# A change to a kernel

A Trainium2 kernel in Tile. Each change is traced through the code before it is run; then its result is given, and at the end why.

## The inputs

From the reference program:

~~~python
D_MODEL = 1024
BATCH = 1
SEQ = 512
DEPTH = 2
GRID_W = 64
CTX_LEN = 256
HEAD_DIM = 64
GROUP_WIDTH = D_MODEL // 4
MIX_WIDTH = 4 * GROUP_WIDTH
S5_WIDTH = GROUP_WIDTH
S5_CH = 16
S5_GROUPS = S5_WIDTH // S5_CH
S5_STATE = 64
NA_HEADS = GROUP_WIDTH // HEAD_DIM
NA_KR = 8
NA_KC = 16
GQA_Q_HEADS = GROUP_WIDTH // HEAD_DIM
GQA_KV_HEADS = max(GQA_Q_HEADS // 2, 1)
GQA_GROUP = GQA_Q_HEADS // GQA_KV_HEADS
GQA_BLOCK = 128
LRU_WIDTH = GROUP_WIDTH
LRU_BLOCKS = GROUP_WIDTH // HEAD_DIM
LRU_BLOCK_DIM = LRU_WIDTH // LRU_BLOCKS
LRU_CONV = 4
LRU_C = 8.0
D_FF = ((8 * D_MODEL // 3 + 127) // 128) * 128
FFN_RES = 0.5
ROPE_BASE = 10000.0
EPS = 1e-6
N_MOD = 9
IN_SPLITS = (S5_WIDTH,
             NA_HEADS * HEAD_DIM, NA_HEADS * HEAD_DIM, NA_HEADS * HEAD_DIM,
             GQA_Q_HEADS * HEAD_DIM, GQA_KV_HEADS * HEAD_DIM, GQA_KV_HEADS * HEAD_DIM,
             LRU_WIDTH, LRU_WIDTH)
IN_COLS = sum(IN_SPLITS)
~~~

The reference program's inputs, by name, type and shape:

~~~text
x: float32 [1, 512, 1024]
c: float32 [1, 1024]
ctx: float32 [1, 256, 1024]
c_ctx: float32 [1024]
w_ada: float32 [2, 1024, 9216]
b_ada: float32 [2, 9216]
g_ffn1: float32 [2, 1024]
w_ffn1_in: float32 [2, 1024, 5632]
w_ffn1_out: float32 [2, 2816, 1024]
g_mix: float32 [2, 1024]
w_in: float32 [2, 1024, 2048]
w_out: float32 [2, 1024, 1024]
s5_lambda_re: float32 [2, 2, 16, 64]
s5_lambda_im: float32 [2, 2, 16, 64]
s5_log_step: float32 [2, 2, 16]
s5_b_re: float32 [2, 2, 16, 64, 16]
s5_b_im: float32 [2, 2, 16, 64, 16]
s5_c_re: float32 [2, 2, 16, 16, 64]
s5_c_im: float32 [2, 2, 16, 16, 64]
s5_d: float32 [2, 256]
s5_w_glu: float32 [2, 256, 256]
na_rpb: float32 [2, 4, 15, 31]
gqa_q_norm: float32 [2, 64]
gqa_k_norm: float32 [2, 64]
lru_conv_w: float32 [2, 4, 256]
lru_conv_b: float32 [2, 256]
lru_w_a: float32 [2, 2, 4, 64, 64]
lru_b_a: float32 [2, 2, 256]
lru_w_x: float32 [2, 2, 4, 64, 64]
lru_b_x: float32 [2, 2, 256]
lru_lambda: float32 [2, 2, 256]
g_ffn2: float32 [2, 1024]
w_ffn2_in: float32 [2, 1024, 5632]
w_ffn2_out: float32 [2, 2816, 1024]
g_final: float32 [1024]
~~~

## The kernel

This version passes the check below. Parts that the changes do not touch are left out, as marked.

~~~python
import math
from contextlib import ExitStack, contextmanager
import numpy as np
import concourse.bass as bass
import concourse.tile as tile
from concourse import mybir
from concourse._compat import with_exitstack
F32 = mybir.dt.float32
F32R = mybir.dt.float32r
AF = mybir.ActivationFunctionType
ALU = mybir.AluOpType
P = 128
D = 1024
NT = D // P
TL = 512
TC = 256
TT = TL + TC
# ... lines 18 to 28 left out
class Net:
    def __init__(self, ctx, tc, A, out):
# ... lines 31 to 33 left out
        self.const = ent(tc.tile_pool(name="const", bufs=1))
        self.small = ent(tc.tile_pool(name="small", bufs=4))
        self.wraw = ent(tc.tile_pool(name="wraw", bufs=3))
        self.wb = ent(tc.tile_pool(name="wb", bufs=2))
        self.psb = ent(tc.tile_pool(name="psb", bufs=2, space=bass.MemoryType.PSUM))
        self.psm = ent(tc.tile_pool(name="psm", bufs=2, space=bass.MemoryType.PSUM))
        self.pool = ent(tc.tile_pool(name="p", bufs=1))
        self.dram = ent(tc.tile_pool(name="dram", bufs=1, space=bass.MemoryType.DRAM))
        self.uid = 0
    def t(self, tag, dt=F32):
        return self.pool.tile([P, TT + 2], dt, name=self.nm(tag), tag=tag, bufs=SLOTS[tag])
    def bank(self, name, tag="psm"):
        return self.psm.tile([P, 512], F32, name=self.nm(name), tag=tag)
    def nm(self, s):
        self.uid += 1
        return f"{s}_{self.uid}"
    def setup(self):
# ... lines 51 to 61 left out
        self.cos, self.sin = (c.tile([P, TL], F32, name=x) for x in ("cos", "sin"))
# ... lines 63 to 74 left out
        for i, f in enumerate(scale):
            f(0)
            for j in range(6 * i, 6 * i + 6):
                if j < 12:
                    raws[j // 6].append(self.load_rows(j % 6, j // 6))
# ... lines 80 to 111 left out
    def load_vectors(self, l, names=None):
        nc, A = self.nc, self.A
        pk = self.small.tile([P, TT], F32, name=self.nm("pack"), tag="sq", bufs=2)[:, :P]
        if l < 2:
            q = nc.scalar if l == 0 and names == self.FIRST else nc.sync
            r0 = n = 0 if names == self.FIRST else self.row0[self.ROWS[2][0]]
            for name, r in names:
                src = A[name][l]
                if len(src.shape) == 2:
# ... lines 121 to 123 left out
            if names == self.REST:
                for i, name in enumerate(("gqa_q_norm", "gqa_k_norm")):
                    for hh in range(2):
                        q.dma_start(pk[n - r0 + i:n - r0 + i + 1, hh * 64:hh * 64 + 64], A[name][l][None, :])
# ... lines 128 to 133 left out
        ps = self.bank("pv", "pst")
# ... lines 135 to 145 left out
        src = self.A["x"][0, t * P:(t + 1) * P, :] if t < 4 else self.A["ctx"][0, (t - 4) * P:(t - 3) * P, :]
        self.nc.sync.dma_start(raw[:, :512], src[:, b * 512:(b + 1) * 512])
        return raw
    def transpose_rows(self, raws):
        nc = self.nc
        self.h = []
        for j in range(NT):
# ... lines 153 to 157 left out
            (nc.vector.tensor_copy if j % 2 else nc.scalar.copy)(h[:, :TT], ps[:, :TT])
            self.h.append(h)
# ... lines 160 to 167 left out
    def ada_first(self, q0, groups, tags):
        nc = self.nc
        st, kg = {}, groups // 2
        def rows(k0, part=None):
            src = self.A["w_ada"][0, :, q0 * 512:q0 * 512 + 1024].rearrange("(k p) c -> p k c", p=P)
            for k in range(k0, k0 + 2) if part != 1 else ():
                for q in range(2):
                    st[k, q] = self.t(tags[2 * k + q])[:, :512]
                    nc.sync.dma_start(st[k, q], src[:, k, q * 512:(q + 1) * 512])
            if part == 0:
                return
            if k0 == 0:
                st["ps"] = self.bank("pa")
            ps = st["ps"]
            for k in range(k0, k0 + 2):
                for q in range(2):
                    o = 32 * (q * kg + k % kg)
                    nc.tensor.matmul(ps[o:o + 2, :], lhsT=self.s2[:, k, :], rhs=st[k, q], start=(k < kg), stop=(k >= NT - kg))
            if k0 + 2 == NT:
                done()
        def done():
            ps, arow = st["ps"], self.t("z")[:, :512]
            nc.vector.memset(arow, 0.0)
            for q in range(groups):
                nc.scalar.copy(arow[32 * q:32 * q + 2, :], ps[32 * q:32 * q + 2, :])
            pt = self.bank("pt", "pst")
            for b in range(4):
                nc.tensor.transpose(pt[:, b * P:(b + 1) * P], arow[:, b * P:(b + 1) * P], self.ident)
            src = pt.rearrange("p (b q g r) -> p g q b r", b=4, g=kg, q=4 // kg)[:, :, :2, :, 0:2]
            self.ada_add(0, 4 * q0, [src[:, g] for g in range(kg)])
        return [lambda part=None, k=k: rows(k, part) for k in range(0, NT, 2)]
    def ada_add(self, l, c, parts):
        n = parts[0].shape[1] * parts[0].shape[2]
        out = self.mods[l][:, c:c + n, :].rearrange("p (q b) r -> p q b r", b=parts[0].shape[2])
        bias = self.col(l, "b_ada", c, n).rearrange("p (q b) -> p q b", b=parts[0].shape[2]).unsqueeze(3).to_broadcast(list(out.shape))
        for i, x in enumerate(parts):
            self.nc.vector.tensor_tensor(out, x, out if i else bias, ALU.add)
    def ada_steps(self, l, q, ring=None):
        nc = self.nc
        acc = []
        def rows(k0):
            raw = (ring() if ring else self.wraw).tile([P, 4, 512], F32, name=self.nm("wa"), tag="wraw")
            nc.sync.dma_start(raw, self.A["w_ada"][l, k0 * P:(k0 + 4) * P, q * 512:(q + 1) * 512].rearrange("(k p) c -> p k c", p=P))
            for k in range(4):
                for r in range(2):
                    s = self.s2[:, k0 + k, r:r + 1]
                    if k0 + k == 0:
                        acc.append(self.small.tile([P, TT], F32, name=self.nm("acc"), tag="sq", bufs=2)[:, :512])
# ... lines 216 to 218 left out
            if k0:
                done()
        def done():
            ps, arow = self.bank("pa")[:, :256], self.t("z")[:, :256]
            for i in range(4):
                nc.tensor.matmul(ps[32 * i:32 * i + 32], lhsT=self.ones.to_broadcast([P, 32]), rhs=acc[i // 2][:, i % 2 * 256:i % 2 * 256 + 256],
                                 start=True, stop=True)
            nc.scalar.copy(arow, ps)
            pt = self.bank("pt", "pst")[:, :256]
            for b in range(2):
                nc.tensor.transpose(pt[:, b * P:(b + 1) * P], arow[:, b * P:(b + 1) * P], self.ident)
            self.ada_add(l, 4 * q, [pt.rearrange("p (b r h x) -> p h b r x", b=2, r=2, h=2)[:, :, :, :, 0]])
        return [lambda k=k: rows(k) for k in (0, 4)]
    def gain_scale(self, l, gname, mi):
        gs = self.small.tile([P, NT, 2], F32, name=self.nm("gs"), tag="gs", bufs=2)
# ... lines 234 to 236 left out
    def gate(self, l, mi, f):
        gt = self.small.tile([P, NT, 2], F32, name=self.nm("gt"), tag="gt", bufs=2)
        self.nc.vector.tensor_scalar_mul(gt, self.mods[l][:, 8 * mi:8 * mi + 8, :], f)
        return gt
    def segs(self, nt):
        return ((0, TL, 0),) if nt == TL else ((0, TL, 0), (TL, TT, 1))
    def hg_shift(self, j, l, mi):
        h, lo = self.hg[j]
        sh = self.mods[l][:, 8 * mi + j, :]
        self.nc.scalar.copy(h[:, 0:2], sh)
        self.nc.vector.tensor_sub(lo[:, 0:2], sh, h[:, 0:2].bitcast(F32))
    def hg_tile(self, j, l, mi, gs, nt):
# ... lines 249 to 252 left out
        self.hg.append((h, lo))
# ... lines 254 to 261 left out
    def sq_tile(self, j, nt, eng=None):
# ... lines 263 to 265 left out
        else:
            sq = self.small.tile([P, TT], F32, name=self.nm("sq"), tag="sq", bufs=2)
            nc.scalar.square(sq[:, :nt], self.h[j][:, :nt])
            (eng or nc.gpsimd).tensor_add(self.ssq[:, :nt], self.ssq[:, :nt], sq[:, :nt])
    def exp_small(self, pool, out, x):
        V, sh = self.nc.vector, list(out.shape)
        k, r, p = (pool.tile(sh, F32, name=self.nm(t), tag=t + str(sh[1]), bufs=1) for t in ("ex_k", "ex_r", "ex_p"))
        i = pool.tile(sh, mybir.dt.int32, name=self.nm("ex_i"), tag="ex_i" + str(sh[1]), bufs=1)
# ... lines 274 to 285 left out
    def rsqrt(self, r, src, scale):
        V, sh = self.nc.vector, list(r.shape)
        v, t = (self.small.tile([P, int(np.prod(sh[1:]))], F32, name=self.nm(x), tag=x + str(len(sh)), bufs=2) for x in ("rs_v", "rs_t"))
# ... lines 289 to 294 left out
        for _ in range(3):
# ... lines 296 to 298 left out
    def rms_factor(self, nt):
        nc = self.nc
        n = nt // P
        ps = self.bank("pr", "pst")
        for i in range(n):
            nc.tensor.matmul(ps[:, i:i + 1], lhsT=self.ssq[:, i * P:(i + 1) * P], rhs=self.ones, start=True, stop=True)
        r = self.small.tile([P, 8], F32, name=self.nm("r6"), tag="r6")
        self.rsqrt(r[:, :n], ps[:, :n], 1.0 / D)
        for b in range(0, n, 4):
            m = min(4, n - b)
            pb = self.bank("pb", "pst")
# ... lines 310 to 312 left out
            nc.scalar.copy(self.R[:, b * P:(b + m) * P], pb[:, :m * P])
    def wload(self, src, k0, kn, c0, cn=256, pool=None):
# ... lines 315 to 317 left out
    def wsplit(self, raw, kn, o):
# ... lines 319 to 321 left out
        nc.scalar.copy(hi[:, :kn], raw[:, :, o:o + P])
        nc.vector.tensor_sub(lo[:, :kn], raw[:, :, o:o + P], hi[:, :kn].bitcast(F32))
        return hi, lo
    def mm(self, chunks, w, xs, kn):
        nc = self.nc
        hi, lo = w
        for k in range(kn):
            xh, xl = xs(k)
            for i, (wt, xt) in enumerate(((hi, xl), (lo, xh), (hi, xh))):
                for dst, (a, b) in chunks:
                    nc.tensor.matmul(dst, lhsT=wt[:, k, :], rhs=xt[:, a:b], start=(k == 0 and i == 0),
# ... lines 333 to 336 left out
        ps = self.psb.tile([P, 1024], F32, name=self.nm("pi"), tag="psb")
# ... lines 338 to 341 left out
    def in_pair(self, wa, wb, nt, late):
        ps = [self.psb.tile([P, 1024], F32, name=self.nm("pi"), tag="psb") for _ in range(2)]
# ... lines 344 to 349 left out
    def ffn(self, l, w_in, w_out, gate, nt, finish, hooks=(), late=None, ring=None):
# ... lines 351 to 357 left out
        def ff_in(f):
# ... lines 359 to 365 left out
            else:
                pa = self.in_tile(self.wsplit(ra, NT, o), nt)
                if f == 0:
                    pb, pc = self.bank("pi"), self.bank("pi")
# ... lines 370 to 374 left out
            bc = self.small.tile([P, 2], F32, name=self.nm("bc"), tag="bc")
# ... lines 376 to 387 left out
            nc.scalar.copy(uh[:, :nt], tb[:, :nt])
# ... lines 389 to 392 left out
        for gi, fn in enumerate(FF):
# ... lines 394 to 406 left out
            for j in range(NT):
# ... lines 408 to 410 left out
                ps = self.psb.tile([P, 1024], F32, name=self.nm("po"), tag="psb")
                ch = tuple((ps[:, a:b], (a, b)) for a, b, _ in self.segs(nt))
# ... lines 413 to 424 left out
    def last_group(self, w_out, f0, fn, raw, ring, u, gate):
        self.tok = [[self.t("g")[:, :512] for _ in range(2)] for _ in range(4)]
        ws = []
        H = TL // 2
        for j in range(NT):
            if j and j % 2 == 0:
                raw = self.wload(w_out, f0, fn, j * P, pool=ring)
            ws.append(self.split_kept(raw, fn, j))
        for hf in range(2):
            c = slice(hf * H, hf * H + H)
            for j in range(NT):
                ps = self.bank("po")[:, :H] if j % 2 else self.psb.tile([P, 1024], F32, name=self.nm("po"), tag="psb")[:, :H]
# ... lines 437 to 445 left out
    def split_kept(self, raw, kn, j):
# ... lines 447 to 453 left out
        else:
            hi, lo = (self.t("g", F32R)[:, :kn * P].rearrange("p (k c) -> p k c", k=kn) for _ in range(2))
        src = raw[:, :, o:o + P]
        nc.scalar.copy(hi, src)
        nc.vector.tensor_sub(lo, src, hi.bitcast(F32))
        return hi, lo
    def final_tile(self, j, hf, c):
        nc, end = self.nc, j == NT - 1
        sq = self.ssq[:, c]
        if j:
            sq = self.small.tile([P, TT], F32, name=self.nm("sq"), tag="sq", bufs=2)[:, c]
        nc.scalar.square(sq, self.h[j][:, c])
        if j and not (end and hf):
            nc.gpsimd.tensor_add(self.ssq[:, c], self.ssq[:, c], sq)
        self.sq = sq
# ... lines 469 to 476 left out
        ps = self.bank("pf", "pst")
        for i in range(2):
            nc.tensor.transpose(ps[:, i * P:(i + 1) * P], hs[:, i * P:(i + 1) * P], self.ident)
        for i in range(2):
            (nc.scalar.copy if i or end or not hf else nc.vector.tensor_copy)(self.tok[2 * hf + i][j // 4][:, j % 4 * P:j % 4 * P + P],
                                                                    ps[:, i * P:(i + 1) * P])
    def sums(self, hf, c):
        nc = self.nc
        ps = self.bank("pr", "psm")
        for i in range(2):
            for k, t in enumerate((self.ssq[:, c], self.sq)[:hf + 1]):
                nc.tensor.matmul(ps[:, i:i + 1], lhsT=t[:, i * P:(i + 1) * P], rhs=self.ones, start=(k == 0), stop=(k == hf))
        self.r = self.small.tile([P, 8], F32, name=self.nm("r6"), tag="r6")
        self.rsqrt(self.r[:, :2], ps[:, :2], 1.0 / D)
    def final(self, hf):
        nc = self.nc
        for i in range(2):
            for b in range(2):
                t, o = self.tok[2 * hf + i][b], (2 * hf + i) * P
                if (i + b) % 2:
                    nc.scalar.activation(t, t, AF.Copy, scale=self.r[:, i:i + 1])
                else:
                    nc.vector.tensor_scalar_mul(t, t, self.r[:, i:i + 1])
                (nc.scalar if b and hf else nc.sync).dma_start(self.out[0, o:o + P, b * 512:(b + 1) * 512], t)
LOG2PI = 1.0 / (2.0 * math.pi)
PI_1 = 6.28125
PI_2 = 0.0019340515136718750
PI_3 = 2.0 * math.pi - PI_1 - PI_2
NC5 = 95
AHEAD = 2000
# ... lines 507 to 513 stand in the diff
class Mixer:
    def __init__(self, net, l, need_ctx):
        self.n, self.l, self.need_ctx = net, l, need_ctx
        self.nc, self.tc, self.A = net.nc, net.tc, net.A
        self.pin = net.tc.keep_in_program_order
        self.ntq = TT if need_ctx else TL
        self.Y = [None] * NT
        self.out = {}
        self.parts = {}
    def t(self, tag, dt=F32, w=TT):
        return self.n.t(tag, dt)[:, :w]
    def psb(self, name):
        return self.n.psb.tile([P, 1024], F32, name=self.n.nm(name), tag="psb")
    def small_t(self, w, tag, bufs=6):
        return self.n.small.tile([P, w], F32, name=self.n.nm(tag), tag=tag, bufs=bufs)
    def unit_t(self, tag, bufs=3):
        return self.X.tile([P, TT], F32, name=self.n.nm(tag), tag=tag, bufs=bufs)
    def run(self, w_in, w_out, gate, finish):
        n, nt = self.n, self.ntq
        self.w_in = w_in
        n.park()
        side = self.beside()
        for i, (jt, m, tag, way) in enumerate(self.TILES):
            if i % 2 == 0:
                with self.tc.high_priority(offset=AHEAD):
                    raw = n.wload(self.w_in, 0, NT, (jt - jt % 2) * P)
            with self.tc.high_priority(offset=AHEAD):
# ... lines 541 to 544 left out
        for _ in self.units:
# ... lines 546 to 548 left out
    def scratch(self, name):
        if hasattr(self, "X"):
            self.held.__exit__(None, None, None)
        if name:
            self.held = self.tc.tile_pool(name=self.n.nm(name), bufs=1, reuse_waits="tile")
# ... lines 554 to 557 left out
    def beside(self):
        self.scratch("x5")
        lru, s5 = self.lru(), self.s5()
        self.units = self.attention()
        step = lambda g, k=1: lambda: [next(g) for _ in range(k)]
        side = {1: [self.s5_in], 2: [step(lru), step(s5)], 3: [step(s5), step(lru)], 4: [step(s5), step(lru, 2)],
                5: [step(s5), step(lru)], 6: [step(s5), step(lru, 2)], 7: [step(s5), step(lru), self.gqa_norm],
                8: [step(s5), self.gqa_scale], 9: [step(s5), self.gqa_turn], 10: [step(s5), self.lru_gate],
                11: [lambda: self.scratch("pp"), step(self.units, FIRST_UNITS)]}
        for i in range(12, 15):
            side[i] = [step(self.units, UNITS[self.l])]
        return side
    def evac(self, ps, nt, tag, way):
        n, nc = self.n, self.nc
        with self.tc.high_priority(offset=AHEAD):
            bc = n.small.tile([P, 2], F32, name=n.nm("bc"), tag="bc")
            nc.vector.tensor_copy(bc, ps[:, 254:256])
            out = self.t(tag)
            if way:
                rows = lambda v: v[:, :TL].rearrange("p (r c) -> p r c", r=8)
                nc.vector.tensor_mul(by_columns(out[:, :TL], way), rows(ps[:, 256:256 + TL]), rows(n.R))
                if nt > TL:
                    nc.vector.tensor_mul(out[:, TL:nt], ps[:, 256 + TL:256 + nt], n.R[:, TL:nt])
# ... lines 581 to 585 left out
    def split(self, src, nt, tag="l", slow=False):
# ... lines 587 to 590 left out
        else:
            nc.scalar.copy(hi[:, :nt], src[:, :nt])
        (nc.gpsimd if slow else nc.vector).tensor_sub(lo[:, :nt], src[:, :nt], hi[:, :nt].bitcast(F32))
        return hi, lo
    def lru(self):
# ... lines 596 to 598 left out
        for gi, w in enumerate((A["lru_w_a"], A["lru_w_x"])):
# ... lines 600 to 604 left out
            wl.append(t)
        cl = self.small_t(12, "lcl", 1)
# ... lines 607 to 609 left out
        hb = self.small_t(8, "lhb", 1)
        for gi, bn in enumerate(("lru_b_a", "lru_b_x")):
            nc.vector.tensor_scalar_mul(hb[:, 4 * gi:4 * gi + 4], col(l, bn, 0, 4), 0.5)
        self.hl = []
        for ct in range(2):
# ... lines 615 to 618 left out
            for a, b, _ in n.segs(TT):
# ... lines 620 to 622 left out
            st = []
            for dr in range(2):
                k = dr * 2 + ct
                r, i = [], []
                for gi, out in enumerate((r, i)):
                    o = self.t("l")
                    for a, b, _ in n.segs(TT):
                        ps = n.bank("pl", "pst")[:, :b - a]
                        nc.tensor.matmul(ps, lhsT=wl[gi][:, k, :], rhs=xc[:, a:b], start=True, stop=True)
                        nc.scalar.activation(o[:, a:b], ps, AF.Tanh, scale=0.5, bias=hb[:, 4 * gi + k:4 * gi + k + 1])
                    out.append(o)
# ... lines 634 to 640 left out
                st.append((r, i, a, s))
                yield
            for r, i, a, s in st:
                nc.scalar.activation(r, r, AF.Sqrt, scale=0.25)
            for dr, (r, i, a, s) in enumerate(st):
                nc.gpsimd.tensor_mul(i, i, r)
                z = (lambda v: v) if dr == 0 else rev
                last = s[:, TT - 1:TT] if dr == 0 else s[:, TL:TL + 1]
                for c0, c1, init in ((TL, TT, 0.0), (0, TL, last)):
                    nc.vector.tensor_tensor_scan(z(s[:, c0:c1]), z(a[:, c0:c1]), z(i[:, c0:c1]), init, ALU.mult, ALU.add)
            h = st[0][3]
            nc.gpsimd.tensor_add(h[:, :self.ntq], h[:, :self.ntq], st[1][3][:, :self.ntq])
            self.hl.append(h)
# ... lines 654 to 656 left out
    def lru_gate(self):
        nc, nt = self.nc, self.ntq
        for ct in range(2):
# ... lines 660 to 662 left out
            self.Y[6 + ct] = y
    def softplus_neg(self, o, lam):
        nc, n = self.nc, self.n
        ab, y, z, z2, s = (self.small_t(4, x, 1) for x in ("sp_ab", "sp_y", "sp_z", "sp_z2", "sp_s"))
# ... lines 667 to 669 left out
        n.exp_small(n.small, y, ab)
        nc.vector.tensor_scalar_add(z, y, 2.0)
        nc.vector.reciprocal(z, z)
        nc.vector.tensor_mul(z, z, y)
        nc.vector.tensor_mul(z2, z, z)
        nc.vector.memset(s, 1.0 / 17.0)
        for k in (15, 13, 11, 9, 7, 5, 3, 1):
            nc.vector.tensor_mul(s, s, z2)
            nc.vector.tensor_scalar_add(s, s, 1.0 / k)
        nc.vector.tensor_mul(s, s, z)
        nc.vector.tensor_scalar_mul(s, s, 16.0)
        nc.vector.tensor_scalar(o, lam, -1.0, 0.0, ALU.mult, ALU.max)
        nc.vector.scalar_tensor_tensor(o, o, 8.0, s, ALU.mult, ALU.add)
    def scores(self, dst, q, k, a, b):
        kh, kl = k
        self.pin(self.nc.tensor.matmul(dst, lhsT=q, rhs=kl[:, a:b], start=True, stop=False))
        self.pin(self.nc.tensor.matmul(dst, lhsT=q, rhs=kh[:, a:b], start=False, stop=True))
    def softmax(self, p, s, acc, bias=None, r=-1.0):
        nc = self.nc
        mx = self.small_t(1, "mx")
        if bias is None:
            bias = self.n.zero.to_broadcast(list(s.shape))
        nc.vector.tensor_tensor_reduce(p, s, bias, r, 3.0e38, ALU.add, ALU.min, accum_out=mx)
        nc.scalar.activation(p, p, AF.Exp, bias=mx, scale=-1.0, accum_out=acc)
    def transposed(self, dst, blocks, scalar, then=lambda i: i):
        n, nc = self.n, self.nc
# ... lines 696 to 703 stand in the diff
            for i, f in enumerate(prep):
                at.setdefault(max(len(todo) - len(prep) + i, 0), []).append(f)
            todo += units
        m = len(todo)
        for i, k in enumerate(self.ORDER[:4]):
            at.setdefault(m - SPLIT_AT + i, []).append(lambda k=k: self.part(k))
        for i in range(m + LAGS[2]):
            for f in at.get(i, ()):
                f()
            if i == 0:
                yield
            if i == GLU_AT:
                self.s5_glu()
            for stage, lag in enumerate(LAGS):
                if 0 <= i - lag < m:
                    todo[i - lag][stage]()
            yield
    def group(self, units, done):
        st = {}
# ... lines 723 to 738 stand in the diff
                    st["o"] = self.n.bank("po")
# ... lines 740 to 751 stand in the diff
    def factors(self, sm, m):
        n, nc = self.n, self.nc
        rs = self.small_t(8, "rs", 2)
        nc.vector.reciprocal(rs[:, :m], sm[:, :m])
        ps = n.bank("py", "pst")
        for u in range(m):
            nc.tensor.matmul(self.part_of(ps, u), lhsT=rs[:, u:u + 1].to_broadcast([P, 64]), rhs=n.ident, start=True, stop=True)
        f = self.t("e", w=512)[:, :64 * m]
        nc.scalar.copy(f, ps[:, :64 * m])
        return f
    def ctx_units(self, qs, ks, vs, y, r=lambda qi, hh: -1.0):
        nc = self.nc
        units = []
        for u in range(4):
            qi, hh = u // 2, u % 2
            def score(acc, qi=qi, hh=hh):
                ps = self.psb("pc")
                self.scores(ps[:, :TC], qs(hh)[:, TL + qi * P:TL + (qi + 1) * P], ks(hh), TL, TT)
                p = self.unit_t("P")
# ... lines 771 to 777 stand in the diff
        self.nts = (self.ntq, self.ntq, TT)
        self.gq = self.small_t(1, "gq", 1)
        nc.vector.tensor_scalar_mul(self.gq, n.col(self.l, "qk", 0), -0.125)
        pn = n.bank("pn", "pst")
        r = n.small.tile([P, 3, 6, 2], F32, name=n.nm("rq"), tag="rq", bufs=1)
        for i, (src, m) in enumerate(zip(self.gts, self.nts)):
            sq = self.t("l")
            nc.scalar.square(sq[:, :m], src[:, :m])
            for b in range(m // P):
                o = i * 12 + b * 2
                nc.tensor.matmul(pn[:, o:o + 2], lhsT=sq[:, b * P:(b + 1) * P], rhs=n.bones, start=True, stop=True)
        for i, m in enumerate(self.nts):
            nb = m // P
            n.rsqrt(r[:, i, :nb], pn[:, i * 12:i * 12 + 2 * nb].rearrange("p (b h) -> p b h", h=2), 1.0 / 64)
        self.rq = r
        for src, m in zip(self.gts[:2], self.nts):
            nc.scalar.activation(src[:, :m], src[:, :m], AF.Copy, scale=self.gq)
        self.rx = self.t("l")
        nc.scalar.copy(self.rx[:, :TT].rearrange("p (b h c) -> p b h c", h=2, c=64),
                       r[:, 2].unsqueeze(3).to_broadcast([P, 6, 2, 64]))
        v = self.out[11]
        self.gv = self.t("l")
        for b in range(0, 6, 3):
            self.transposed(self.gv[:, b * P:(b + 3) * P], [v[:, i * P:(i + 1) * P] for i in range(b, b + 3)], 1)
    def gqa_scale(self):
        n, nc = self.n, self.nc
        src = self.gts[2]
        for a, b, _ in n.segs(TT):
            pb = n.bank("pb", "pst")
# ... lines 807 to 809 left out
    def gqa_turn(self):
        n, nc = self.n, self.nc
        for src in self.gts:
            pr = n.bank("pr", "pst")
            nc.tensor.matmul(pr, lhsT=n.perm, rhs=src[:, :TL], start=True, stop=True)
            tmp = self.t("l")
            nc.vector.tensor_mul(tmp[:, :TL], pr, n.sin)
            nc.gpsimd.tensor_mul(src[:, :TL], src[:, :TL], n.cos)
            nc.gpsimd.tensor_add(src[:, :TL], src[:, :TL], tmp[:, :TL])
    def stack_q(self, src, nt, scale=1.0, tag="g"):
        nc, out = self.nc, []
        for hh in range(2):
            a, b = 64 * hh, 64 - 64 * hh
# ... lines 823 to 826 left out
            out.append(q)
        return out
    def stack_k(self, src, hh, tag="g"):
        nc = self.nc
        a, b = 64 * hh, 64 - 64 * hh
        kh, kl = self.n.t(tag, F32R), self.n.t(tag, F32R)
        nc.scalar.copy(kh[a:a + 64, :TT], src[a:a + 64, :])
# ... lines 834 to 837 left out
    def stack_ks(self, src):
        nc = self.nc
        kh, kl, kh2, kl2 = (self.n.t("g", F32R) for _ in range(4))
        nc.scalar.copy(kh[:, :TT], src)
        nc.vector.tensor_sub(kl[:, :TT], src, kh[:, :TT].bitcast(F32))
        for k, k2 in ((kh, kh2), (kl, kl2)):
            for a in (0, 64):
                nc.gpsimd.dma_start(k2[a:a + 64, :TT], k[64:128, :TT])
            nc.gpsimd.dma_start(k[64:128, :TT], k[0:64, :TT])
        return (kh, kl), (kh2, kl2)
    def gqa(self, kv):
        n, nc, nt = self.n, self.nc, self.ntq
        keep = {}
        tag = "g" if kv else "e"
        def keys():
            keep["k"] = self.stack_k(self.gts[2], kv, tag)
            self.Y[4 + kv] = self.t("l")
        def queries():
            keep["q"] = self.stack_q(self.gts[kv], nt, tag=tag)
        def v(kt, hh=0):
            return self.gv[:, kt * P + kv * 64:kt * P + kv * 64 + 64]
        units = []
        for u in range(8):
            qi, hh = u // 2, u % 2
            def score(acc, qi=qi, hh=hh):
                ps = self.psb("ps")
                for a, b, _ in n.segs(TT):
                    self.scores(ps[:, a:b], keep["q"][hh][:, qi * P:(qi + 1) * P], keep["k"], a, b)
                p = self.unit_t("P")
# ... lines 867 to 873 stand in the diff
        return [keys, queries], todo
    W0 = (32, 24, 8, 0)
    MV = (2, 1, 1, 0)
    def na_gather(self, head):
        nc, d = self.nc, self.n.rpb
        g = self.t("e")
        rows = g[:, :384].rearrange("(c r) x -> r c x", r=8)
        for rq in range(8):
            src = bass.AP(d.tensor, d.offset + 64 + ((self.l * 4 + head) * 15 + 7 - rq) * 31 - 16, [[1, 16], [31, 8], [1, 48]])
            nc.sync.dma_start(rows[rq].rearrange("c (k m) -> c k m", k=8), src)
        return g[:, :384].rearrange("p (k m) -> p k m", k=8)
    def na_bias(self, gs, v):
        G = self.nc.gpsimd
        bt = [self.t("e", w=512) for _ in range(2)]
        m0 = (16, 8, 0)[v]
        for hh in range(2):
            G.memset(bt[hh][:, 256:512], 0.0)
            G.tensor_add(bt[hh][:, :256].rearrange("p (m k) -> p m k", k=8), gs[hh][:, :, m0:m0 + 32].rearrange("p k m -> p m k"),
                         self.mask[:, v * 256:v * 256 + 256].rearrange("p (m k) -> p m k", k=8))
        return bt
    def na(self, ht):
        n, nc, nt = self.n, self.nc, self.ntq
        keep = {}
        offs = [64 * i for i in range(7)] + [TL, TL + P]
        def bias():
            if ht == 0:
                self.mask = self.t("e")
                nc.sync.dma_start(self.mask, self.A["k_mask"].rearrange("p v k -> p (v k)"))
            keep["gs"] = [self.na_gather(2 * ht + hh) for hh in range(2)]
# ... lines 903 to 906 left out
        def values():
            v = self.out[6 + ht]
            keep["v"] = [self.t("l") for _ in range(2)]
            for i in range(3):
                self.transposed(keep["v"][i // 2][:, i % 2 * 384:i % 2 * 384 + 384], [v[:, o:o + P] for o in offs[3 * i:3 * i + 3]], i % 2)
        def v_at(i, hh):
            return keep["v"][i // 6][:, i % 6 * P + 64 * hh:i % 6 * P + 64 * hh + 64]
        units = []
        for u in range(8):
            qi, hh = u // 2, u % 2
            def score(acc, qi=qi, hh=hh):
                if qi != 2 and hh == 0:
                    keep["b"] = self.na_bias(keep["gs"], self.MV[qi])
                w = self.W0[qi] * 8
                ps = self.psb("ps")[:, :512]
                q = keep["q"][hh][:, qi * P:(qi + 1) * P]
                self.scores(ps[:, :256], q, keep["k"][hh], w, w + 256)
                self.scores(ps[:, 256:512], q, keep["k"][hh], TL, TT)
                p = self.unit_t("P")[:, :512]
                self.softmax(p, ps, acc, keep["b"][hh])
                return p
            units.append((score, 4, lambda i, qi=qi, hh=hh: v_at(self.W0[qi] // 8 + 2 * i if i < 2 else 5 + i, hh)))
        def y():
            if self.Y[2 + ht] is None:
                self.Y[2 + ht] = self.t("l")
            return self.Y[2 + ht]
        def done(o, r):
            nc.vector.tensor_mul(y()[:, :TL].rearrange("p (r c) -> p r c", r=8), by_columns(o, -1), by_columns(r, -1))
        todo = self.group(units, done)
        if self.need_ctx:
            todo = mixed(todo, self.ctx_units(lambda hh: keep["q"][hh], lambda hh: keep["k"][hh], lambda i, hh: v_at(7 + i, hh), y))
        return [bias, keys, queries, values], todo
    def s5_in(self):
        n, nc = self.n, self.nc
        self.ud = n.dram.tile([16, 16, 8, P], F32, name=n.nm("s5u"))
        for i in range(2):
            for hf in range(2):
                usc = self.t("z", w=512)
                v = [list(x) for x in usc.ap]
                for c0, a, b in ((32, 0, TL), (0, TL, TT), (96, TL, TT)):
                    out = bass.AP(usc.tensor, usc.offset + 3 * P + c0, [v[0], [1, (b - a) // 8], [-P, 4]])
                    nc.scalar.copy(out, self.out[i][:, a:b].rearrange("p (c s) -> p c s", s=8)[:, :, 4 * hf:4 * hf + 4])
                nc.sync.dma_start(self.ud[8 * i:8 * i + 8, :, 4 - 4 * hf:8 - 4 * hf].rearrange("g h s c -> (g h) (s c)"), usc)
    def s5(self):
# ... lines 951 to 954 left out
        def x(shape, tag, bufs):
            return X.tile(shape, F32, name=n.nm(tag), tag=tag, bufs=bufs)
        def first(pr):
            g0 = 2 * pr
            U, T = x([P, 2, P], "U", 2), x([P, 2, P], "T", 2)
            for g in range(2):
                nc.sync.dma_start(U[:, g, :], self.ud[g0 + g].rearrange("h s c -> s h c"))
            nc.sync.dma_start(T, co.td[:, g0:g0 + 2])
            Gs, Ws = [], []
            for d in range(2):
                W, tab = x([P, 2, 2, P], "W", 4), x([P, 2, 2 * NC5], "tab", 4)
                nc.sync.dma_start(W, co.wd[:, 8 * d + pr])
                nc.sync.dma_start(tab, co.tab[:, 8 * d + pr])
                C, S = tab[:, 0], tab[:, 1]
                px = n.bank("px")
                for g in range(2):
                    nc.tensor.matmul(px[:, g * NC5:(g + 1) * NC5], lhsT=W[:, 0, g], rhs=U[:, g, 33 * d:33 * d + NC5],
                                     start=True, stop=True)
                pv = px[:, :2 * NC5]
                tz = self.t("z")
                t1, t2, z = (tz[:, i * 2 * NC5:(i + 1) * 2 * NC5] for i in range(3))
                V.tensor_mul(t1, pv, C)
                V.tensor_mul(t2[0:64], pv[64:128], S[64:128])
                V.tensor_mul(t2[64:128], pv[0:64], S[0:64])
                V.tensor_add(t1, t1, t2)
                w = (lambda y: y) if d == 0 else rev
                for g in range(2):
                    c = slice(g * NC5, (g + 1) * NC5)
                    rho = co.rho[:, 16 * d + g0 + g:16 * d + g0 + g + 1].to_broadcast([P, NC5])
                    V.tensor_tensor_scan(w(z[:, c]), rho, w(t1[:, c]), 0.0, ALU.mult, ALU.add)
                V.tensor_mul(t2[0:64], z[64:128], S[64:128])
                V.tensor_mul(t2[64:128], z[0:64], S[0:64])
                G.tensor_mul(z, z, C)
                G.tensor_sub(z, z, t2)
                Gs.append(z)
                Ws.append(W)
            return g0, U, T, Gs, Ws
        def second(g0, U, T, Gs, Ws):
            py = n.bank("py")
            yv = py[:, :256].rearrange("p (g c) -> p g c", g=2)
            for g in range(2):
                gf, gr = (z[:, g * NC5:(g + 1) * NC5] for z in Gs)
                cf, cr = (W[:, 1, g] for W in Ws)
                nc.tensor.matmul(yv[:, g, 0:96], lhsT=T[:, g], rhs=U[:, g, 0:96], start=True, stop=False)
                nc.tensor.matmul(yv[:, g, 1:96], lhsT=cf, rhs=gf, start=False, stop=False)
                nc.tensor.matmul(yv[:, g, 32:96], lhsT=cr, rhs=gr[:, 0:64], start=False, stop=True)
                if self.need_ctx:
                    nc.tensor.matmul(yv[:, g, 96:127], lhsT=cr, rhs=gr[:, 64:95], start=True, stop=True)
            Y = x([P, 2, 96], "Y", 2)
            nc.scalar.copy(Y[:, :, 0:64], yv[:, :, 32:96])
            if self.need_ctx:
                nc.scalar.copy(Y[:, :, 64:96], yv[:, :, 0:32])
                V.tensor_add(Y[:, :, 64:95], Y[:, :, 64:95], yv[:, :, 96:127])
            for g in range(2):
                nc.sync.dma_start(self.yd[g0 + g].rearrange("h t c -> t h c")[:, :, :nch], Y[:, g, :nch])
        prev = None
        for pr in range(9):
            cur = first(pr) if pr < 8 else None
            if prev:
                with self.tc.high_priority(offset=-LAG):
                    second(*prev)
# ... lines 1016 to 1018 left out
    def s5_glu(self):
# ... lines 1020 to 1022 left out
        for i in range(2):
# ... lines 1024 to 1028 left out
            parts.append(self.split(z, nt))
            ys.append(z)
        raw = n.wload(self.A["s5_w_glu"][l], 0, 2, 0)
        for m in range(2):
            ps = self.psb("pg")
            n.mm(tuple((ps[:, a:b], (a, b)) for a, b, _ in n.segs(nt)), n.wsplit(raw, 2, m * P), lambda k: parts[k], 2)
            sg = self.t("l")
            nc.scalar.activation(sg[:, :nt], ps[:, :nt], AF.Tanh, scale=0.5)
            nc.gpsimd.tensor_scalar(sg[:, :nt], sg[:, :nt], 0.5, 0.5, ALU.mult, ALU.add)
            nc.gpsimd.tensor_mul(ys[m][:, :nt], ys[m][:, :nt], sg[:, :nt])
            self.Y[m] = ys[m]
    ORDER = (6, 7, 0, 1, 4, 5, 2, 3)
    def part(self, k):
        self.parts[k] = self.split(self.Y[k], self.ntq, "l" if k in (4, 5, 2) else "z", k in self.ORDER[:4])
    def out_proj(self, w_out, gate, finish):
        n, nt = self.n, self.ntq
        for k in self.ORDER[4:]:
            self.part(k)
        for j in range(NT):
            if j % 2 == 0:
                raw = n.wload(w_out, 0, NT, j * P)
            hi, lo = n.wsplit(raw, NT, (j % 2) * P)
            ps = self.psb("po")
            ch = tuple((ps[:, a:b], (a, b)) for a, b, _ in n.segs(nt))
            for c, k in enumerate(self.ORDER):
                xh, xl = self.parts[k]
                for i, (wt, xt) in enumerate(((hi, xl), (lo, xh), (hi, xh))):
                    for dst, (a, b) in ch:
                        self.nc.tensor.matmul(dst, lhsT=wt[:, k, :], rhs=xt[:, a:b], start=(c == 0 and i == 0),
                                              stop=(c == NT - 1 and i == 2))
            n.unpark(j, nt)
# ... lines 1060 to 1068 stand in the diff
    return bass.AP(ap.tensor, ap.offset + (cnt - 1) * st, [p, [-st, cnt]])
def by_columns(ap, way):
    st = [list(x) for x in ap.ap]
    return bass.AP(ap.tensor, ap.offset + (504 if way < 0 else 0), [st[0], [1, 8], [8 * way, 64]])
def tables():
    f = (10000.0 ** (-np.arange(16, dtype=np.float32) / np.float32(16))).astype(np.float32)
    t = np.arange(TL)
    ang = {}
    for nme, pos in (("r", t // 64), ("c", t % 64)):
        ang[nme] = (pos.astype(np.float32)[None, :] * f[:, None]).astype(np.float32)
    a64 = np.concatenate([ang["r"], ang["r"], ang["c"], ang["c"]])
    a = np.concatenate([a64, a64])
    perm = np.zeros((P, P), np.float32)
    for m in range(P):
        if m % 32 < 16:
            perm[m + 16, m] = -1.0
        else:
            perm[m - 16, m] = 1.0
    bones = np.zeros((P, 2), np.float32)
    bones[:64, 0] = 1.0
    bones[64:, 1] = 1.0
    mask = np.zeros((P, 3, 32, 8), np.float32)
    for v, (c0, w0) in enumerate(((0, 0), (16, 8), (48, 32))):
        for g in range(16):
            cs = min(max(c0 + 15 - g - 8, 0), 48)
            ck = w0 + np.arange(32)
# ... lines 1095 to 1107 left out
class S5Coef:
# ... lines 1109 to 1116 left out
    def steps(self):
        pool = lambda x: self.tc.tile_pool(name=self.n.nm(x), bufs=1, reuse_waits="tile")
        def first():
            self.pa, self.pw = pool("s5a"), pool("s5b")
            self.Z, self.W = self.pa.__enter__(), self.pw.__enter__()
            self.base()
        def second():
            self.tables()
            self.pw.__exit__(None, None, None)
            self.pw = pool("s5c")
            self.W = self.pw.__enter__()
# ... lines 1128 to 1131 left out
        st = [first, second, lambda: self.load(0)]
        for d in range(2):
            st.append(lambda d=d: self.bc(d))
            w = [lambda g=g: self.weights(g) for g in range(16 * d, 16 * d + 16, 2)]
            st += w[:5] + ([lambda: self.load(1)] if d == 0 else []) + w[5:]
        return st + [last]
    def s(self, tag, w=32):
        return self.W.tile([P, w], F32, name=self.n.nm(tag), tag=tag)
    def base(self):
# ... lines 1141 to 1149 left out
        for i, src in enumerate((A["s5_lambda_re"], A["s5_lambda_im"])):
# ... lines 1151 to 1155 left out
        ps = n.bank("pl")
# ... lines 1157 to 1218 left out
    def load(self, d):
        n, nc, A, l = self.n, self.nc, self.A, self.l
        self.B = [self.s("B0", 256), self.s("B1", 256)]
        for i, src in enumerate((A["s5_b_re"], A["s5_b_im"])):
# ... lines 1223 to 1231 left out
        for hf in range(2):
            for i, src in enumerate((A["s5_c_re"], A["s5_c_im"])):
# ... lines 1234 to 1236 left out
    def bc(self, d):
# ... lines 1238 to 1250 left out
        for hf in range(2):
            ps = n.bank("pc")
# ... lines 1253 to 1256 left out
    def tables(self):
# ... lines 1258 to 1277 left out
        for g in range(0, 16, 4):
            tb = [self.W.tile([P, 4, NC5], F32, name=n.nm(x), tag=x) for x in ("tbc", "tbs", "tbt")]
            C, S, T = tb
# ... lines 1281 to 1298 left out
            for d in range(2):
                k = 8 * d + g // 2
                for ri in range(2):
                    dst = self.tab[64 * ri:64 * ri + 64, k:k + 2]
                    hp = slice(64 * d, 64 * d + 64)
                    nc.gpsimd.dma_start(dst[:, :, 0, :], pair(C[hp]))
                    nc.gpsimd.dma_start(dst[:, :, 1, :], pair((S if ri else N)[hp]))
    def weights(self, g0):
# ... lines 1307 to 1314 left out
        T = t("wt")
# ... lines 1316 to 1325 left out
        ps = n.bank("pw")
        rows = W
        if d == 1:
            rows = t("wr")
            v = [list(x) for x in rows.ap]
            for i in range(2):
                nc.scalar.copy(bass.AP(rows.tensor, rows.offset + i * P + 112, [v[0], [-16, 8], [1, 16]]),
# ... lines 1333 to 1341 left out
        nc.scalar.copy(wt, ps[:, 0:256])
# ... lines 1343 to 1363 left out
def spread(hooks, steps, first=0):
    ends = [sum(FF[:i + 1]) - 1 for i in range(len(FF))]
    free = [f for f in range(first, NFF) if f not in ends]
    for i, s in enumerate(steps):
        hooks[free[i * len(free) // len(steps)]].append(s)
@with_exitstack
def body(ctx: ExitStack, tc: tile.TileContext, A, out):
# ... lines 1371 to 1373 left out
    for l in range(2):
        last = l == 1
        hooks = [[] for _ in range(NFF)]
        if l == 0:
            for i, f in enumerate([s for q in (4, 5) for s in n.ada_steps(0, q)]):
                hooks[1 + i].append(f)
# ... lines 1380 to 1382 left out
        for i, st in enumerate(n.s5c[l].steps()):
            hooks[S5_FIRST[i] if i < 3 else S5_AT + (i - 3) * S5_BY // 20].append(st)
        st = {}
        def fin(j, l=l, key="mix", gname="g_mix", m=3, nt=TT):
            if j == 0:
                st[key] = n.gain_scale(l, gname, m + 1)
            n.hg_tile(j, l, m, st[key], nt)
# ... lines 1390 to 1392 left out
        nt = TL if last else TT
# ... lines 1394 to 1396 left out
        hooks = [[] for _ in range(NFF)]
# ... lines 1398 to 1401 left out
        with tc.tile_pool(name=n.nm("ring"), bufs=3 if last else 2, reuse_waits="tile") as more:
            ring.append(more)
            n.ffn(l, A["w_ffn2_in"][l], A["w_ffn2_out"][l], lambda: n.gate(l, 8, 0.5), nt, end, hooks, ring=more if last else None)
# ... lines 1405 to 1410 left out
def kernel(**inputs):
# ... lines 1412 to 1417 left out
    for name, a in given.items():
        arrays[f"in_{name}_dram"] = a
        A[name] = nc.dram_tensor(f"in_{name}_dram", a.shape, mybir.dt.from_np(a.dtype), kind="ExternalInput").ap()
    out = nc.dram_tensor("out_0_dram", (1, TL, D), F32, kind="ExternalOutput").ap()
# ... lines 1422 to 1425 left out
~~~

## The check

Each version is built for the chip and then run in the instruction-level simulator with its race detector on. The run must end, and the outputs must be finite and agree with the reference within bounds. A version can fail by a data race, a semaphore race, a deadlock, NaN or inf, wrong values, a read of memory that it has not written, or a refusal by the build. The simulator fills memory that was never written with NaN and refuses most reads of bytes that still belong to an earlier tile. Tile gives a tile its slot at its first write; tiles of one tag take their slots in the order in which the code first writes them, while other ready work may be reordered; a deadlock over slots is found when the kernel is built.

## Change 1, to the kernel above

~~~diff
--- before.py
+++ after.py
@@ -507,7 +507,7 @@
 GLU_AT = 8
 UNITS = (3, 1)
 SPLIT_AT = 3
-MIX_AT = 2
+MIX_AT = 4
 FIRST_UNITS = 1
 LAG = 0
 LAGS = (0, 2, 3)
@@ -696,8 +696,10 @@
         ps = n.bank("pt", "pst")
         for i, blk in enumerate(blocks):
             then(nc.tensor.transpose(ps[:, i * P:(i + 1) * P], blk, n.ident))
-        w = len(blocks) * P
-        (nc.scalar.copy if scalar else nc.vector.tensor_copy)(dst, ps[:, :w])
+        src = ps[:, :len(blocks) * P]
+        if len(dst.shape) == 3:
+            src = src.rearrange("p (b c) -> p b c", c=P)
+        (nc.scalar.copy if scalar else nc.vector.tensor_copy)(dst, src)
     def attention(self):
         todo, at = [], {}
         for prep, units in [self.gqa(0), self.gqa(1), self.na(0), self.na(1)]:
@@ -723,16 +725,10 @@
         out = []
         m = len(units)
         for u, (score, blocks, vs) in enumerate(units):
-            def first(u=u, score=score):
-                if u == 0:
-                    st["sm"] = self.small_t(8, "sm", 3)
-                st[u] = score(st["sm"][:, u:u + 1])
             def second(u=u, blocks=blocks):
                 p = st[u]
                 pt = self.unit_t("PT", 4)
-                h = (blocks + 1) // 2 if blocks > 4 else blocks
-                for c, b in enumerate(range(0, blocks, h)):
-                    self.transposed(pt[:, b * P:(b + h) * P], [p[:, i * P:(i + 1) * P] for i in range(b, b + h)], (c + u) % 2, self.pin)
+                self.transposed(pt[:, :blocks * P], [p[:, i * P:(i + 1) * P] for i in range(blocks)], u % 2, self.pin)
                 st[u] = pt
             def third(u=u, blocks=blocks):
                 if u == 0:
@@ -740,12 +736,49 @@
                 if u % 2:
                     for i in range(blocks):
                         for hh in range(2):
-                            self.pin(self.nc.tensor.matmul(self.part_of(st["o"], u - 1 + hh), lhsT=units[u - 1 + hh][2](i),
-                                                           rhs=st[u - 1 + hh][:, i * P:(i + 1) * P], start=(i == 0), stop=(i == blocks - 1)))
+                            self.pv(self.part_of(st["o"], u - 1 + hh), units[u - 1 + hh][2](i), st[u - 1 + hh][:, i * P:(i + 1) * P],
+                                    i, blocks)
                 if u == m - 1:
                     done(st["o"], self.factors(st["sm"], m))
-            out.append((first, second, third))
+            out.append((self.scored(st, u, score), second, third))
         return out
+    def group4(self, units, done):
+        st = {}
+        out = []
+        m = len(units)
+        for k in range(m):
+            u = k // 4 * 4 + k % 2 * 2 + k % 4 // 2
+            q, hh = k % 2, k % 4 // 2
+            score, blocks, vs = units[u]
+            h = min(blocks, 3)
+            def second(u=u, q=q, hh=hh, blocks=blocks, h=h):
+                if q == 0:
+                    st["t", u // 4, hh] = [self.unit_t("PT", 4) if hh == 0 else self.n.small.tile([P, TT], F32, name=self.n.nm("PT"), tag="sq", bufs=2)
+                                   for _ in range(0, blocks, h)]
+                for c, b in enumerate(range(0, blocks, h)):
+                    dst = st["t", u // 4, hh][c][:, :2 * h * P].rearrange("p (b q c) -> p b q c", b=h, q=2)[:, :, q]
+                    self.transposed(dst, [st[u][:, i * P:(i + 1) * P] for i in range(b, b + h)], (c + u) % 2, self.pin)
+            def third(k=k, u=u, blocks=blocks, h=h):
+                if k == 0:
+                    st["o"] = self.n.bank("po")
+                if k % 4 == 3:
+                    o = (u - 3) // 2 * P
+                    for i in range(blocks):
+                        for hh in range(2):
+                            self.pv(st["o"][64 * hh:64 * hh + 64, o:o + 2 * P], units[hh][2](i),
+                                    st["t", u // 4, hh][i // h][:, i % h * 2 * P:(i % h + 1) * 2 * P], i, blocks)
+                if k == m - 1:
+                    done(st["o"], self.factors(st["sm"], m))
+            out.append((self.scored(st, u, score), second, third))
+        return out
+    def scored(self, st, u, score):
+        def first():
+            if u == 0:
+                st["sm"] = self.small_t(8, "sm", 3)
+            st[u] = score(st["sm"][:, u:u + 1])
+        return first
+    def pv(self, dst, v, p, i, blocks):
+        self.pin(self.nc.tensor.matmul(dst, lhsT=v, rhs=p, start=(i == 0), stop=(i == blocks - 1)))
     def part_of(self, o, u):
         a, c = u % 2 * 64, u // 2 * P
         return o[a:a + 64, c:c + P]
@@ -771,7 +804,7 @@
                 self.softmax(p[:, :TC], ps[:, :TC], acc, r=r(qi, hh))
                 return p
             units.append((score, 2, lambda i, hh=hh: vs(i, hh)))
-        return self.group(units, lambda o, r: nc.vector.tensor_mul(y()[:, TL:TT], o[:, :TC], r[:, :TC]))
+        return self.group4(units, lambda o, r: nc.vector.tensor_mul(y()[:, TL:TT], o[:, :TC], r[:, :TC]))
     def gqa_norm(self):
         n, nc = self.n, self.nc
         self.gts = [self.out[k] for k in (8, 9, 10)]
@@ -867,7 +900,7 @@
                 self.softmax(p, ps[:, :TT], acc, r=self.rq[:, kv, qi, hh:hh + 1])
                 return p
             units.append((score, 6, v))
-        todo = self.group(units, lambda o, r: nc.vector.tensor_mul(self.Y[4 + kv][:, :TL], o, r))
+        todo = self.group4(units, lambda o, r: nc.vector.tensor_mul(self.Y[4 + kv][:, :TL], o, r))
         if self.need_ctx:
             todo = mixed(todo, self.ctx_units(lambda hh: keep["q"][hh], lambda hh: keep["k"], lambda i, hh: v(4 + i),
                                               lambda: self.Y[4 + kv], lambda qi, hh: self.rq[:, kv, 4 + qi, hh:hh + 1]))
@@ -1060,9 +1093,7 @@
             n.residual(j, ps, gate, nt)
             finish(j)
 def mixed(units, more):
-    for i in range(0, len(more), 2):
-        at = MIX_AT + 2 * i
-        units[at:at] = more[i:i + 2]
+    units[MIX_AT:MIX_AT] = more
     return units
 def rev(ap):
     (p, (st, cnt)) = [list(x) for x in ap.ap]
~~~

### Trace

1. Hunks in order.
 - `MIX_AT` goes from 2 to 4.
 - `transposed` accepts a 3-D destination and views the PSUM source as `p (b c)`.
 - `group` loses its inline `first` and its split of more than 4 blocks. It now issues through `scored` and `pv`.
 - `group4` is new. It touches tag "PT" (4 slots, pool X), tag "sq" (2 slots, pool small), psm bank "po" and "pst" banks.
 - `ctx_units` and the gqa main units use `group4`; the na main units stay on `group`.
 - `mixed` inserts all extra units at one place.

2. Unit order in `group4`. `u = k // 4 * 4 + k % 2 * 2 + k % 4 // 2` gives, for k=0..7, u = 0,2,1,3,4,6,5,7.
 - With qi=u//2 and hh=u%2, k=0 is (0,0), k=1 is (1,0), k=2 is (0,1), k=3 is (1,1), and k=7 is u=7, (3,1).
 - The local `hh = k % 4 // 2` equals u%2 in every case, and `q = k % 2` is qi's parity. It is a permutation with no unit lost.
 - For ctx, m=4 and only k=0..3 occur.

3. Is `sm` made before it is used? `scored` makes it at u==0, which is k=0, the first call. Each later unit takes column u. `factors` reads columns :m at k==m-1. By then every `first` has run in code, so 8 (or 4) columns are written.

4. Transposed shapes for gqa: blocks=6, h=3, so two tiles come from `range(0, 6, 3)`.
 - The slice `[:, :2*3*128]` is 768 = TT columns. Rearranged to b=3, q=2, c=128 and indexed `[:, :, q]`, it is [128,3,128].
 - The source is `ps[:, :384]` viewed as [128,3,128]; shapes match and one 512-column bank holds it.
 - For ctx, h=2 gives one tile, 512 columns, destination [128,2,128].
 - Remaining callers pass 2-D destinations and skip the branch. The `group` unit with blocks=4 writes 512 columns from a full bank.
 - `group` no longer splits, so 6 blocks there would overflow the bank. Its one remaining caller in the printed code is `na`, with 4.

5. Are both halves of a tile written before PV reads it? k=0 makes and writes the q=0 stripes, k=1 the q=1 stripes under key `("t", u // 4, 0)`. k=2 and k=3 do the same for hh=1. The read is in `third` at k%4==3, one trip after the `second` of k=3 (lags 3 and 2). The rhs `i % h * 2 * P` to +256 is block i%3 with both q, all written; `i // h` picks tile 0 for i=0..2 and 1 for i=3..5.

6. PV destination. `o = (u - 3) // 2 * P`: k=3 gives u=3, o=0; k=7 gives u=7, o=256.
 - Columns o..o+127 are the even qi and the next 128 the odd one, as `part_of` lays out (u//2*128) for `factors`. So o and r multiply matching entries.
 - `units[hh][2](i)` takes unit 0 or 1. The gqa `v` ignores qi and hh. The ctx lambda binds hh and ignores qi, so values are right.

7. Do accumulation flags disturb each other in "po"? The hh=0 group is on partitions 0-63 and hh=1 on 64-127, different quadrants. The Trainium skill's PSUM page says `first_mm` clears bits over the bank and written quadrants, not data. The second block's start (k=7) comes after the first block's six matmuls closed, and only its bits are cleared, so its sums stand. An output of 256 fp32 columns fits one bank.

8. Can PT slots run out? At trip i the order is first(i), second(i-2), third(i-3). With ctx, positions are main 0-3, ctx 4-7, main 8-11.
 - i=2 takes 2 PT. i=6 takes 1 for ctx in `second` (3 live), then third(3) frees 2.
 - i=10 takes 2 (3 live), then frees the ctx one. i=14 takes 2 for the next gqa (4 live), before third(11) frees 2. The peak is 4 of 4 and no request needs a later release.
 - Layer 1, without ctx: i=6 takes 2 beside 2 live, 4 again.
 - For na: the m0..m3 tiles are taken at i=2..5, and the first two are freed at i=4. Ctx takes one at i=6 with two still live. At i=10 m4 takes one beside the ctx tile. No overflow.

9. Can "sq" deadlock with 2 slots? Main hh=1 takes 2 at i=4, read by third(3) at i=6. Ctx takes 1 at i=8, released at i=10. Main block two takes 2 at i=12, released at i=14; the next gqa takes them at i=16. Every release precedes in code.
 - So a pinned transpose never waits on a pinned matmul that comes later in code.
 - Other printed users of "sq" are `load_vectors`, `ada_steps`, `sq_tile` and `final_tile`. `out_proj`'s `finish` writes come after the last unit. The hook lines for ada are partly left out, but the printed ones sit in the ffn, outside `run`. The pool small outlives X's change of scratch.

10. P has 3 slots. first(i) takes one and second(i-2) is the last reader, so 3 are live at most. `third` no longer reads `st[u]`, and `st[u]` stays P.

11. Does the new mix shift tag "e"? Before: m0 m1 c0 c1 m2 m3 c2 c3 m4..; now m2 runs at position 2 instead of 4.
 - `na_bias` for qi=1 now comes in first(2), ahead of the previous group's `factors` tile in third(-1) of that trip. Live then: mask 1, gs 2, bias 2, f 1 = 6; the qi=0 bias was last read at i=1.
 - SLOTS is left out. Near the end of na(0), na(1)'s `bias` hook has made 2 more gs, while na(0)'s mask, 2 gs and 2 bias are live: 7. That point is unchanged in a version that builds, so 6 fits.
 - Ctx `done` still comes at position 7 and main `done` at 11, so later "e" and "l" requests keep their trips. The prep indices use len(todo), unchanged.

12. Is `keep["b"]` still right in na? Main order stays u=0..7, m2 renews it for qi=1, and qi=2 reuses it with MV 1. Ctx units never read it. Lazy `y()` is made at ctx `done`, before main `done`, as before.

13. psm has 2 slots: main "po" and ctx "po" are both open at i=10 and ctx closes in that trip. Main closes at i=14, and the next group's first write comes later. `s5_glu` takes psb, not psm, and s5's px and py belong to the steps before attention.

14. Operand legality: ScalarE and VectorE read fp32 PSUM and write strided fp32 SBUF; PE reads fp32 from SBUF. GpSimd gets no new PSUM operand. New names are bound: `scored` and `pv` are methods of Mixer, and `h`, `q`, `hh` are default arguments.

15. Weighing: no fault was found. The riskiest new access is the hh=1 tile borrowed from "sq" with only two slots. It is closed by `if k % 4 == 3:`, whose matmuls come two trips before the next `q == 0` request on that tag. The remaining doubt lies in omitted lines that may hold "sq" or "e" tiles. The forecast is that the version passes.

Verdict before the run: it passes the check (chance of passing: 91 in 100).

### Result

The version passed the check. It also gave the right result on a Trainium2 chip.

## Why change 1 passed

A near version read memory that it had not written, or went out of bounds:

~~~text
RuntimeError: Attempt to read data for sbuf tensor PT_2994_21288 (id: 2322) accessed memory that's potentially conflicting with
  - tab_2898_20712 (line 989, id: 2256)
~~~

From that version to this one:

~~~diff
--- before.py
+++ after.py
@@ -754,8 +754,8 @@
             def second(u=u, q=q, hh=hh, blocks=blocks, h=h):
                 if q == 0:
-                    st["t", hh] = [self.unit_t("PT", 4) if hh == 0 else self.n.small.tile([P, TT], F32, name=self.n.nm("PT"), tag="sq", bufs=2)
+                    st["t", u // 4, hh] = [self.unit_t("PT", 4) if hh == 0 else self.n.small.tile([P, TT], F32, name=self.n.nm("PT"), tag="sq", bufs=2)
                                    for _ in range(0, blocks, h)]
                 for c, b in enumerate(range(0, blocks, h)):
-                    dst = st["t", hh][c][:, :2 * h * P].rearrange("p (b q c) -> p b q c", b=h, q=2)[:, :, q]
+                    dst = st["t", u // 4, hh][c][:, :2 * h * P].rearrange("p (b q c) -> p b q c", b=h, q=2)[:, :, q]
                     self.transposed(dst, [st[u][:, i * P:(i + 1) * P] for i in range(b, b + h)], (c + u) % 2, self.pin)
             def third(k=k, u=u, blocks=blocks, h=h):
@@ -767,5 +767,5 @@
                         for hh in range(2):
                             self.pv(st["o"][64 * hh:64 * hh + 64, o:o + 2 * P], units[hh][2](i),
-                                    st["t", hh][i // h][:, i % h * 2 * P:(i % h + 1) * 2 * P], i, blocks)
+                                    st["t", u // 4, hh][i // h][:, i % h * 2 * P:(i % h + 1) * 2 * P], i, blocks)
                 if k == m - 1:
                     done(st["o"], self.factors(st["sm"], m))
~~~

The easy place to break is the hand-over between the two four-unit blocks of `group4` without context units (layer 1). `attention` calls the stages of one trip in the order `first(i)`, `second(i-2)`, `third(i-3)`. At i=6 `second` of k=4 (q=0, hh=0) therefore makes new PT tiles before `third` of k=3 emits the first block's PV matmuls. The key `st["t", u // 4, hh]` keeps the blocks apart: u=4 stores under 1, u=3 reads under 0.

The near version keyed on `st["t", hh]`. There `third` of k=3 would pick up k=4's hh=0 tiles. Their q=0 stripes belong to the wrong block, and their q=1 stripes are written only by k=5 at i=7. The rhs takes 256 columns, both q, so it reads columns not yet written. The message fits: a read of a PT tile meets `tab`, an S5 tile. Likely those bytes held it before pool `pp` replaced `x5`. The message does not name the matmul.

With context units, k=4 sits at position 8 and its `second` runs at i=10, so the short key would have been harmless there. The rule comes from the code's call order; the message shows the unwritten read.

The trace in hindsight. The forecast was right. Step 5 decided it: it quoted the key `("t", u // 4, 0)` and placed the read one trip after the `second` of k=3. It did not ask what `second` of k=4 stores in that same trip, so the need for `u // 4` went unstated, though step 8 recounted the layer 1 overlap (2 new beside 2 live at i=6). The final step ranked the two-slot "sq" tile riskiest instead.

Recounted: PT peaks at 4, "sq" at 2, P at 3. Step 11 infers that tag "e" fits although `SLOTS` is left out, and step 9 leaves some ada and hook lines unseen; the pass settles both for the build and simulator. The chip run gave the right result.

To carry over. When a software-pipelined group keeps tiles in a dictionary across stages, list the stage calls of one trip in code order and check that the next block's producer cannot rebind a key before the previous block's consumer looks it up, separately for the case with no other units inserted between the blocks.
